# A change to a kernel

A Trainium2 kernel in raw Bass. Each change is traced through the code before it is run; then its result is given, and at the end why.

## The inputs

From the reference program:

~~~python
D_MODEL = 1024
BATCH = 1
SEQ = 256
DEPTH = 2
GRID_W = 64
CTX_LEN = 256
D_MIX = D_MODEL
HEAD_DIM = 64
ATT_W = D_MIX // 2
N_HEADS = ATT_W // HEAD_DIM
N_KV_HEADS = 2
GQA_GROUP = N_HEADS // N_KV_HEADS
KV_W = N_KV_HEADS * HEAD_DIM
CONV_W = D_MIX // 4
FOUR_W = D_MIX - ATT_W - CONV_W
FOUR_HEADS = 4
FOUR_HEAD_DIM = FOUR_W // FOUR_HEADS
CONV_K = 31
WINDOW = 128
BLOCK = 128
ROPE_BASE = 10000.0
EPS = 1e-6
NEG_INF = -1e30
SPLITS = (ATT_W, KV_W, KV_W, ATT_W, CONV_W, CONV_W, CONV_W, FOUR_W, FOUR_W)
IN_W = ATT_W + 2 * KV_W + ATT_W + 3 * CONV_W + 2 * FOUR_W
DEPTH_2 = 1
ROPE_THETA = 10000.0
RMS_EPS = 1e-6
Q_BLOCK = 128
A_HEADS = 8
A_KV_HEADS = 2
IDX_HEADS = 4
IDX_DIM = 64
TOPK_MAX = 256
B_PATTERNS = ((128, 1), (512, 4), (2048, 16))
B_N_GROUPS = 3
B_HEADS = 8
MEM_LEN = 256
M_HEADS = 4
M_HEAD_DIM = 128
BRANCH_WIDTH = 512
N_BRANCHES = 3
MOE_GROUPS = 4
EXPERTS_PER_GROUP = 4
N_EXPERTS = 16
MOE_TOPK = 2
EXPERT_HIDDEN = 512
IN_WIDTH = 6212
def setup_inputs(seed=0):
    out = dict(first_inputs(seed))
    for name, value in second_inputs(seed + 1).items():
        if name != "x":
            out[name + "_2"] = value
    return out
def setup_inputs(seed=0):
    import zlib
    import numpy as np
    out = dict(_drawn_inputs(seed))
    spreads = {}
    factors = {'attn_sink': 8.0,
     'conv_b': 3.333,
     'conv_ln_g': 4.75,
     'conv_ln_b': 3.989,
     'b_four': 4.503,
     'g_mem_2': 8.0,
     'b_gate_2': 2.725,
     'b_group_2': 29.84,
     'b_sub_2': 43.792,
     'g_final_2': 7.774,
     'g_ffn_2': 6.942}
    for name, (base, spread) in spreads.items():
        noise = np.random.default_rng([zlib.crc32(name.encode()), seed]).standard_normal(out[name].shape)
        drawn = base * np.exp(spread * noise) if base else spread * noise
        out[name] = jnp.asarray(drawn.astype(out[name].dtype))
    for name, factor in factors.items():
        out[name] = (out[name] * factor).astype(out[name].dtype)
    return out
~~~

## The kernel

This version passes the check below. Parts that the changes do not touch are left out, as marked.

~~~python
from contextlib import ExitStack
import numpy as np
import concourse.bass as bass
from concourse import mybir
ALU = mybir.AluOpType
ACT = mybir.ActivationFunctionType
AX = mybir.AxisListType
F32 = mybir.dt.float32
P = 128
D = 1024
KT = D // P
SEQ = 256
TT = SEQ // P
# ... lines 14 to 18 left out
N_EXP, EPG, TOPK = 16, 4, 64
NEG = -1e30
GONE = -3e38
EPS = 1e-6
CB, CA, KK, VV, QQ, FU, GA, GC, GF = 0, 2, 4, 5, 6, 10, 12, 16, 18
# ... lines 24 to 40 left out
ADA_BLOCKS = 4
ADA_CHUNKS = DEPTH * 6 // ADA_BLOCKS
FILLS = ([("gate", 0), ("gate", 1), ("ada", 1), ("gate", 2), ("gate", 3), ("ada", 2), ("gate", 4), ("gate", 5)],
# ... lines 44 to 50 left out
def fill_of(layer, what, x):
# ... lines 52 to 54 left out
    bank = 1 if what == "ada" or x == GATES - 1 else 0
    before = [fill_of(0, *f)[0] for f in FILLS[0][:n - ADA_BLOCKS] if (f[0] == "ada") == bank]
# ... lines 57 to 65 left out
PAIRS = N_EXP // 2
N_UNITS = BASE + PAIRS * PAIR_UNITS
PLACES, RING_AT = 22, 13
AGAIN = PAIR_UNITS * (PAIRS - 2) + PLACES
CAP = 64
PASSES = SEQ // CAP
EC = PASSES * N_EXP + 2
COL = {}
_n = 0
for _name, _w in [("c", 16), ("b_ada0", 24), ("b_ada1", 24), ("norm_g0", 8), ("norm_g1", 8), ("final_g", 8),
                  ("g_mix", 8), ("g_mem", 8), ("g_ffn", 8), ("b_gate", 24),
                  ("conv_w0", 62), ("conv_w1", 62), ("conv_b0", 2), ("conv_b1", 2), ("ln_g0", 2), ("ln_g1", 2),
                  ("ln_b0", 2), ("ln_b1", 2), ("b_four0", 2), ("b_four1", 2), ("sink", 16), ("b_route", 40),
                  ("eps", 1), ("eps_eps", 1)]:
    COL[_name] = (_n, _n + _w)
    _n += _w
N_COL = _n
# ... lines 83 to 89 stand in the diff
N_C0 = _n
C1 = {}
_n = 0
for _name, _w in [("cos", 256), ("sin", 256), ("dft0", 256), ("dft1", 256), ("bc", 128), ("bs", 128),
                  ("band0", 512), ("band1", 512)]:
    C1[_name] = (_n, _n + _w)
    _n += _w
N_C1 = _n
# ... lines 98 to 104 left out
def constants():
    f = np.float32
    c0, c1, c2 = np.zeros((P, N_C0), f), np.zeros((P, N_C1), f), np.zeros((P, N_C2), f)
    i = np.arange(P)
    c0[:, slice(*C0["ident"])] = np.eye(P)
    c0[:, slice(*C0["ones_d"])] = 1.0 / D
    c0[:, slice(*C0["ones_c"])] = 1.0 / CONV_W
    c0[:, slice(*C0["tri"])] = np.concatenate([(i[:, None] < i[None, :]), np.ones((P, P))], 1)
# ... lines 113 to 119 stand in the diff
        d = i % 32
        freq = f(10000.0) ** (-np.arange(half, dtype=f) / f(half))
        ang = (pos_of[d // half][:, tok].astype(f) * freq[d % half][:, None]).astype(f)
        c[:, slice(*table["cos"])] = np.cos(ang)
        c[:, slice(*table["sin"])] = np.sin(ang) * np.where(i % HD < 32, -1, 1)[:, None]
    rope(c1, C1, 16, np.stack([tok // 64, tok % 64]))
    rope(c2, C2, 32, tok[None])
# ... lines 127 to 147 left out
def build(nc, w_stream, ada_in, x_in, mem_in, cols_in, wfour_in, wsmall_in, c0_in, c1_in, c2_in, gf_in, mv_kept, mem_kept, rows, out):
    ctx = ExitStack()
    with ctx:
        def sb(name, shape):
            return ctx.enter_context(nc.sbuf_tensor(name, shape, F32))
        def sem(name):
            return ctx.enter_context(nc.semaphore(name))
        ring = sb("ring", [P, SLOTS, UNIT, KT * P])
        X = sb("X", [P, 2, KT, SEQ])
        H = sb("H", [P, 2, KT, SEQ])
        PR = sb("PR", [P, 2 * IN1, SEQ])
        UN = sb("UN", [P, 4352])
        Y = sb("Y", [P, 16, SEQ])
        NB = sb("NB", [P, 2048])
        RS, RI, SA = (NB[:, n:n + 512] for n in (0, 512, 1024))
        RT = NB[:, 1536:2048].rearrange("p (b n) -> p b n", b=2)
        MOD = sb("MOD", [P, DEPTH, ADA, 2])
        MODF = MOD.rearrange("p l t s -> p (l t) s")
# ... lines 166 to 173 left out
        SQ = sb("SQ", [P, 2, 512])
        c0 = sb("c0", [P, N_C0])
# ... lines 176 to 182 left out
        wsmall = sb("wsmall", [P, KT, 24])
        NP = ctx.enter_context(nc.sbuf_tensor("NP", [P, 3], mybir.dt.int32))
        IW = sb("IW", [P, TT, 8])
        M8 = sb("M8", [P, TT, 8])
        RO = sb("RO", [P, 192])
        warm = sb("warm", [P, 24])
        CM = sb("CM", [P, TT, N_EXP])
        RV = sb("RV", [P, 2, TT])
# ... lines 191 to 197 left out
        CV = UN[:, 1144:2168].rearrange("p (t s n) -> p t s n", t=2, s=2)
        FT = UN[:, 2168:3192].rearrange("p (t n) -> p t n", t=4)
        VT = UN[:, 3192:3704].rearrange("p (t n) -> p t n", t=4)
# ... lines 201 to 210 left out
        MA = X1[:, 512:1024].rearrange("p (t n) -> p t n", t=TT)
        RL = X1[:, 1024:2048].rearrange("p (h n) -> p h n", h=4)
# ... lines 213 to 219 left out
        SEL = E1[:, 5632:5888].rearrange("p (t n) -> p t n", t=TT)
        PX = E1[:, 5888:5888 + TT * EC].rearrange("p (t n) -> p t n", t=TT)
        MK1 = E1[:, 6032:6064].rearrange("p (t n) -> p t n", t=TT)
        CN = E1[:, 6064:6072]
        SW = X1[:, 0:256].rearrange("p (t n) -> p t n", t=TT)
        SWT = X1[:, 256:512]
        XT = H[:, 0, :, :].rearrange("p k n -> p (k n)").rearrange("p (t n) -> p t n", t=TT)
# ... lines 227 to 239 stand in the diff
        Y1, X0, H1 = (x.rearrange("p k n -> p (k n)") for x in (Y, X[:, 0, :, :], H[:, 1, :, :]))
        ASIDE = {
            0: MORE[:, 0:2048], 1: UN[:, 0:2048], 2: UN[:, 2048:4096], 3: SP[:, 0:2048], 4: SP[:, 2048:4096], 5: SP[:, 4096:6144],
            6: E1[:, 6144:8192], 7: E1[:, 8192:10240], 8: CW[:, 0:2048], 9: CW[:, 2048:4096], 10: X1[:, 0:2048],
            11: Y1[:, 0:2048], 12: Y1[:, 2048:4096], 19: H1[:, 0:2048], 20: NB[:, 0:2048], 21: X0[:, 0:2048]}
        aside_in = {n: sem(f"aside_in{n}") for n in ASIDE}
        ADA0 = [x.rearrange("p (k n) -> p k n", n=512) for x in (
            Y1[:, 0:2048], Y1[:, 2048:4096], *(E1[:, a:a + 2048] for a in range(0, 10240, 2048)), MORE[:, 0:2048])]
        ada_landed = [sem(f"ada_landed{b}") for b in range(ADA_BLOCKS)]
        mem_first, mem_scaled, first_ms, first_root, m_inverse, mod_ready, open_ready, open_taken, mv_stored, mv_in = (
            sem(n) for n in ("mem_first", "mem_scaled", "first_ms", "first_root", "m_inverse", "mod_ready", "open_ready",
                             "open_taken", "mv_stored", "mv_in"))
        unit_in = [sem(f"unit_in{i}") for i in range(SLOTS)]
        unit_free = sem("unit_free")
        def place_of(n):
            place = n % PLACES
# ... lines 256 to 259 left out
        cols_in_s, c0_in_s, consts_in, c2_in_s, out_s = (
            sem(n) for n in ("cols_in", "c0_in", "consts_in", "c2_in", "out_stored"))
        gains_made, gains_root, mem_root, mem_normed, mem_stored, keys_in, keys_ready, keys_taken = (
            sem(n) for n in ("gains_made", "gains_root", "mem_root", "mem_normed", "mem_stored", "keys_in", "keys_ready",
                             "keys_taken"))
        x_in_s = [sem("x_in_lo"), sem("x_in_hi")]
        lin_ready, lin_taken = sem("lin_ready"), sem("lin_taken")
        aux_ready, aux_taken = sem("aux_ready"), sem("aux_taken")
        scores_ready, scores_taken = sem("scores_ready"), sem("scores_taken")
        bias_ready, probs_ready, sink_in = (sem(n) for n in ("bias_ready", "probs_ready", "sink_in"))
        fill_ready, fill_taken, gates_act, gated = (sem(n) for n in ("fill_ready", "fill_taken", "gates_act", "gated"))
        probs_scaled, gates_in = sem("probs_scaled"), sem("gates_in")
        silu_c, sinks_ready, pads_ready = sem("silu_c"), sem("sinks_ready"), sem("pads_ready")
        sq_ready, sq_added = sem("sq_ready"), sem("sq_added")
        dve_step = sem("dve_step")
        roped, conv_done, conv_sq, conv_norm, conv_act, four_even, four_odd = (
            sem(n) for n in ("roped", "conv_done", "conv_sq", "conv_norm", "conv_act", "four_even", "four_odd"))
        idx_mask, merged, gains_ready = sem("idx_mask"), sem("merged"), sem("gains_ready")
        NORMS = ["l0", "l1", "fin1", "mix"]
        ffn_in, ffn_scale, tk_ready, tk_in = (sem(n) for n in ("ffn_in", "ffn_scale", "tk_ready", "tk_in"))
        normed = {n: sem(f"normed_{n}") for n in NORMS}
        shifted = {n: sem(f"shifted_{n}") for n in ("l0", "l1")}
# ... lines 282 to 287 stand in the diff
        summed, squared, f_scale, f_rms, finished, f_inverse, gained, finished_lo = (
            sem(n) for n in ("summed", "squared", "f_scale", "f_rms", "finished", "f_inverse", "gained", "finished_lo"))
        (e_first, e_third, e_silu, e_hidden, e_turned, e_hid_in, e_gathered, e_te_in, e_y, e_y_lo, e_y_hi, e_sel, e_sw,
         e_swt, e_swt_in, e_out, pairs_in) = (sem(n) for n in (
             "e_first", "e_third", "e_silu", "e_hidden", "e_turned", "e_hid_in", "e_gathered", "e_te_in", "e_y", "e_y_lo",
             "e_y_hi", "e_sel", "e_sw", "e_swt", "e_swt_in", "e_out", "pairs_in"))
        def col(name, i=0, n=1):
            a = COL[name][0] + i
            return cols[:, a:a + n]
        def t0(name):
            return c0[:, slice(*C0[name])]
# ... lines 299 to 305 left out
        def item(q, ks, mask, vs, bank, scale, sink=None, to=None, qs=None):
# ... lines 307 to 345 left out
        first, scored_first, n, extra = {}, {}, 0, 0
# ... lines 347 to 355 left out
        turn = {}
# ... lines 357 to 360 left out
        def _(pe):
            mm, tr = nc.tensor.matmul, nc.tensor.transpose
            at = {"lin": 0, "aux": 0, "block": 0, "sq": 0, "owed": 0, "open": 0}
            def lin_bank(key=None):
                n = at["lin"]
                if n >= 2:
                    pe.wait_ge(lin_taken, n - 1)
                at["lin"] += 1
                if key is not None:
                    turn[key] = n
                return lin[n % 2]
            def aux_bank(key=None):
                n = at["aux"]
                if n >= 2:
                    pe.wait_ge(aux_taken, n - 1)
                at["aux"] += 1
                if key is not None:
                    turn[key] = n
                return aux[n % 2]
            def frees(m):
                if at["owed"]:
                    at["owed"] -= 1
                    m.then_inc(unit_free, 1)
# ... lines 384 to 397 left out
            def product(dst, rhs, wait_k=None, order=range(KT)):
                w = block_of_weights()
                for n, k in enumerate(order):
                    if wait_k:
                        wait_k(n)
                    m = mm(dst, w[:, k, :], rhs(k), start=n == 0, stop=n == KT - 1)
                    if n < KT - 1:
                        frees(m)
                return m
# ... lines 407 to 455 left out
            def projected_out(key, rhs, n, wait_k, order=range(KT)):
                for t in range(KT):
                    bank = aux_bank((*key, t))
                    product(bank[:, 0:n], rhs, wait_k if t == 0 else None, order).then_inc(aux_ready, 1)
# ... lines 460 to 609 left out
            for layer in range(DEPTH):
                L = f"l{layer}"
                ns = 2 if layer == 0 else 1
                for t in TILES1[4:] if layer == 0 else TILES1:
                    both = layer == 0 or t == KK
# ... lines 615 to 695 left out
            pe.wait_ge(lin_taken, turn["bv", 2, 1] + 1)
            pe.wait_ge(mv_in, 16)
            pe.wait_ge(aux_taken, turn["turn", ("in2", AV)] + 1)
            pe.wait_ge(idx_mask, 1)
            def gate(t, b):
                bank = lin_bank(("gate", t, b))
                product(bank[:, 0:SEQ], lambda k: H[:, 0, k, :]).then_inc(lin_ready, 1)
            def early_gate(i):
                if i in GATE_STEPS:
                    n = GATES_FROM + GATE_STEPS.index(i)
                    pe.wait_ge(fill_taken, n - 1)
                    product(sc[:, n % 2, 512:512 + SEQ], lambda k: H[:, 0, k, :]).then_inc(fill_ready, 1)
            attention("abm", early_gate)
            for mp in range(4):
                for n in range(max(EARLY, 6 * mp), 6 * mp + 6):
                    gate(*divmod(n, 3))
                if mp == 0:
                    turn["prefetch"] = at["block"] // UNIT + SLOTS
                    attended("abm")
                for b in range(3):
                    w = block_of_weights()
                    for i in range(2):
                        bank = aux_bank(("branch", 2 * mp + i, b))
                        for k in range(4):
                            m = mm(bank[:, 0:SEQ], w[:, 4 * i + k, :], Y[:, 4 * b + k, :], start=k == 0, stop=k == 3)
# ... lines 721 to 764 stand in the diff
                        for tt in range(TT):
                            a = 4 * half + k
                            m = mm(sc[:, 0, a * P:(a + 1) * P], TK[:, tt, a * P:(a + 1) * P], SEL[:, tt, :],
                                   start=tt == 0, stop=tt == TT - 1)
                    m.then_inc(e_gathered, 1)
            pe.wait_ge(tk_in, TT)
            pe.wait_ge(e_sel, 1)
            gather()
            pe.wait_ge(aux_taken, at["aux"])
            pe.wait_ge(lin_taken, at["lin"])
            assert at["owed"] == 0
            def experts(i, late=0, last=False):
                def unit(j):
                    n = PAIR_UNITS * (i if isinstance(i, int) else PAIRS - 1 if last else PAIRS - 2) + j
                    w, landed, rounds = place_of(n)
                    if not last:
                        pe.wait_ge(landed, 16 * (rounds + late))
                    elif n < AGAIN:
                        pe.wait_ge(landed, 16 * rounds)
                    else:
                        pe.wait_ge(landed, 16 * (rounds - 1) + 16 * late)
# ... lines 786 to 791 stand in the diff
                                c = slice(x * CAP, (x + 1) * CAP)
                                m = mm(bank[c, :], left[:, k, c], w[:, k % 2 * 2 + x, :], start=k == 0, stop=k == n_k - 1)
                                if x == 0 or k % 2 == 0:
                                    frees(m)
                                elif k < n_k - 1:
                                    m.then_inc(unit_free, 1)
                        if between and j == 0:
# ... lines 799 to 806 stand in the diff
                    pe.wait_ge(e_sw, 1)
                    for tt in range(TT):
                        m = tr(sc[:, 1, tt * P:(tt + 1) * P], SW[:, tt, :], t0("ident"))
                    m.then_inc(e_swt, 1)
                else:
                    pe.wait_ge(e_sel, i + 2)
                    gather([0])
# ... lines 814 to 817 left out
                for k in range(4):
                    m = tr(aux[0][:, k * P:(k + 1) * P], HS[:, k * P:(k + 1) * P], t0("ident"))
# ... lines 820 to 844 left out
        def _(sp):
# ... lines 846 to 862 left out
            with sp.Fori(1, full) as r:
                for slot in range(SLOTS):
                    sp.wait_ge(unit_free, SLOTS * r + slot - SLOTS + 1)
                    load(SLOTS * r + slot, slot)
            for u in range(SLOTS * full, turn["prefetch"]):
                sp.wait_ge(unit_free, u - SLOTS + 1)
                load(u, u % SLOTS)
            sp.wait_ge(aux_ready, V_TURN[first["abm"] + len(STAGES["abm"]) - 1] + 1)
            for n in range(RING_AT - 2):
                sp.dma_start(ASIDE[n], w_stream[BASE + n].rearrange("p b n -> p (b n)")).then_inc(aside_in[n], 16)
            again = turn["prefetch"] // SLOTS + 1
            for u in range(turn["prefetch"], min(head, SLOTS * again)):
                sp.wait_ge(unit_free, u - SLOTS + 1)
                load(u, u % SLOTS)
            with sp.Fori(again, head // SLOTS) as r:
                for slot in range(SLOTS):
                    sp.wait_ge(unit_free, SLOTS * r + slot - SLOTS + 1)
                    load(SLOTS * r + slot, slot)
            def load_expert(u, n):
                w, landed, _ = place_of(n)
                src = w_stream[u] if isinstance(u, int) else w_stream[bass.ds(u, 1)].rearrange("u p b n -> (u p) b n")
                sp.dma_start(w.rearrange("p (b n) -> p b n", b=UNIT), src).then_inc(landed, 16)
            for u in range(head // SLOTS * SLOTS, head):
                sp.wait_ge(unit_free, u - SLOTS + 1)
                load(u, u % SLOTS)
            sp.wait_ge(aux_ready, turn["branch", KT - 1, 2] + 1)
            for n in (RING_AT - 2, RING_AT - 1):
                load_expert(BASE + n, n)
            for n in range(RING_AT, RING_AT + SLOTS):
                sp.wait_ge(unit_free, BASE + n - RING_AT - SLOTS + 1)
# ... lines 893 to 899 stand in the diff
            for n in range(PLACES, AGAIN):
                sp.wait_ge(unit_free, BASE + n - PLACES + 1)
                load_expert(BASE + n, n)
            sp.wait_ge(pairs_in, 1)
            last_pair = sp.value_load(NP[0:1, 1:2], min_val=PAIRS - 1, max_val=PAIRS * PASSES - 1)
            with sp.If(last_pair > PAIRS - 1):
                with sp.Fori(PAIRS - 1, last_pair) as i:
                    for j in range(PAIR_UNITS):
                        sp.wait_ge(unit_free, BASE + PAIR_UNITS * (i - 1) + j + 1)
                        load_expert(BASE + PAIR_UNITS * (i % PAIRS) + j, PAIR_UNITS * (PAIRS - 2) + j)
            for n in range(AGAIN, PAIRS * PAIR_UNITS):
                sp.wait_ge(unit_free, BASE + PAIR_UNITS * (last_pair - 1) + n - AGAIN + 1)
                load_expert(BASE + n, n)
            for tt in range(TT):
                sp.wait_ge(finished, tt + 1)
                sp.wait_ge(finished_lo, tt + 1)
                sp.dma_start(out[tt], XT[:, tt, :]).then_inc(out_s, 16)
            sp.wait_ge(out_s, TT * 16)
        @block.scalar
        def _(act):
            fn = nc.scalar.activation
            at = {"lin": 0, "sq": 0, "warm": 0}
            def take():
                n = at["lin"]
                at["lin"] += 1
                act.wait_ge(lin_ready, n + 1)
                return lin[n % 2]
            ropes = [0]
            def half_turned(bank):
# ... lines 929 to 932 left out
                for q in range(4):
                    r = q ^ 1
                    to = RT[32 * q:32 * q + 32, n % 2, :]
                    if len(bank.shape) == 3:
                        ins = fn(to.rearrange("p (two i) -> p two i", two=TT), bank[32 * r:32 * r + 32, :, :], ACT.Copy)
                    else:
                        ins = fn(to, bank[32 * r:32 * r + 32, 0:SEQ], ACT.Copy)
# ... lines 940 to 1044 left out
            for layer in range(DEPTH):
# ... lines 1046 to 1056 left out
                for t in TILES1:
# ... lines 1058 to 1062 left out
                    if t == GF + 1:
                        act.wait_ge(mv_stored, 16)
                        act.wait_ge(mem_stored, 16)
                        for s in range(2):
                            for tt in range(TT):
                                x, bank = s * TT + tt, take()
                                ins = fn(VT[:, x, :], bank[:, 0:P], ACT.Copy)
                                if s < ns:
                                    ins = fn(FT[:, x, :], bank[:, P:384], ACT.Copy)
# ... lines 1072 to 1084 left out
                    ins = fn(P1[:, t, 0:n, :], bank, ACT.Sigmoid if t < CA else ACT.Copy)
                    if t in ROPED1:
                        ins = half_turned(bank)
# ... lines 1088 to 1129 left out
            for t in range(IN2):
# ... lines 1131 to 1136 left out
                else:
# ... lines 1138 to 1140 left out
                    ins = fn(to, bank, ACT.Copy)
                    if t in ROPED2:
                        ins = half_turned(bank)
                    ins.then_inc(lin_taken, 1)
            def early_gate(i):
                if i in GATE_STEPS:
                    n = GATES_FROM + GATE_STEPS.index(i)
                    act.wait_ge(fill_ready, n + 1)
                    fn(GT(*divmod(n - GATES_FROM, 3)), sc[:, n % 2, 512:512 + SEQ], ACT.Copy).then_inc(fill_taken, 1)
            attention("abm", early_gate)
            act.wait_ge(fill_taken, GATES_FROM + EARLY)
            for t in range(KT):
                for b in range(3):
                    g = GT(t, b)
                    if 3 * t + b < EARLY:
                        fn(g, g, ACT.Sigmoid, bias=col("b_gate", b * KT + t)).then_inc(gates_in, 1)
                    else:
                        fn(g, take()[:, 0:SEQ], ACT.Sigmoid, bias=col("b_gate", b * KT + t)).then_inc(lin_taken, 1)
            warm_up(ACT.Sqrt)
            for k in range(KT):
                act.wait_ge(aux_taken, turn["out2", k] + 1)
                if k >= 2:
                    act.wait_ge(sq_added, (KT - 1) * at["sq"] + max(1, k - 2))
# ... lines 1164 to 1182 stand in the diff
                for half in halves:
                    act.wait_ge(e_gathered, 2 * n + half + 1)
                    fn(TE[:, 4 * half:4 * half + 4, :].rearrange("p k n -> p (k n)"), sc[:, 0, half * 512:(half + 1) * 512],
                       ACT.Copy).then_inc(e_te_in, 1)
            gathered(0)
            def experts(i, last=False):
                act.wait_ge(e_first, i + 1)
                fn(SG, lin[0][:, :], ACT.Silu).then_inc(e_silu, 1)
# ... lines 1191 to 1193 left out
                fn(HT.rearrange("p k n -> p (k n)"), aux[0][:, :], ACT.Copy).then_inc(e_hid_in, 1)
# ... lines 1195 to 1198 left out
                fn(YS[:, 0:512], aux[1][:, :], ACT.Copy).then_inc(e_y_lo, 1)
# ... lines 1200 to 1208 left out
            fn(YS[:, 512:1024], aux[0][:, :], ACT.Copy).then_inc(e_y_hi, 1)
# ... lines 1210 to 1245 left out
        def _(dve):
            v = nc.vector
            at = {"aux": 0, "step": 0, "sq": 0}
            def step(ins):
                at["step"] += 1
                ins.then_inc(dve_step, 1)
                return at["step"]
            def after(n):
                dve.wait_ge(dve_step, n)
            def take(key=None):
                n = at["aux"]
                assert key is None or turn[key] == n, (key, turn[key], n)
                at["aux"] += 1
                dve.wait_ge(aux_ready, n + 1)
                return aux[n % 2]
# ... lines 1261 to 1285 left out
            def modulation(chunk):
                bank = take(("mod", chunk)).rearrange("p (c j s) -> p c j s", c=4, j=ADA_BLOCKS)
                tiles = slice(16 * chunk, 16 * (chunk + 1))
                for s in range(2):
                    ins = v.tensor_tensor(MODF[:, tiles, s].rearrange("p (j c) -> p c j", c=4), bank[:, :, :, s],
# ... lines 1291 to 1364 left out
            for layer in range(DEPTH):
# ... lines 1366 to 1408 left out
                def conv(n_taps):
                    for _ in range(min(n_taps, len(taps))):
# ... lines 1411 to 1413 left out
                        if k == 0:
                            ins = v.tensor_scalar(CV[:, t, 0:ns, :], u, w, col(f"conv_b{layer}", t), ALU.mult, ALU.add)
                        else:
                            ins = v.scalar_tensor_tensor(out=CV[:, t, 0:ns, :], in0=u, scalar=w, in1=CV[:, t, 0:ns, :],
# ... lines 1418 to 1430 left out
                for t in range(2):
                    ins = v.tensor_tensor(CV[:, t, 0:ns, :], CV[:, t, 0:ns, :], bank[:, 0:n].rearrange("p (s n) -> p s n", s=ns), ALU.subtract)
                ins.then_inc(aux_taken, 1)
                dve.wait_ge(aux_taken, at["aux"])
                for t in range(2):
                    ins = v.tensor_tensor(SQ[:, t, 0:n].rearrange("p (s n) -> p s n", s=ns), CV[:, t, 0:ns, :], CV[:, t, 0:ns, :], ALU.mult)
# ... lines 1437 to 1446 left out
                def conv_normed():
                    dve.wait_ge(lin_taken, turn[L, "var"] + 1)
                    after(step(v.reciprocal(RI[:, 0:n], RS[:, 0:n])))
                    for t in range(2):
                        ins = v.tensor_tensor(CV[:, t, 0:ns, :], CV[:, t, 0:ns, :], RI[:, 0:n].rearrange("p (s n) -> p s n", s=ns), ALU.mult)
# ... lines 1452 to 1471 left out
                for t in range(KT):
                    bank = take((L, "out", t))
                    for s in range(ns):
                        ins = v.scalar_tensor_tensor(out=X[:, s, t, :], in0=bank[:, s * SEQ:(s + 1) * SEQ],
# ... lines 1476 to 1489 left out
            for t in range(IN2):
# ... lines 1491 to 1495 left out
                    v.tensor_copy(AVT[:, :, :], take(("turn", ("in2", AV)))[:, 0:SEQ].rearrange("p (t n) -> p t n", t=TT)).then_inc(aux_taken, 1)
# ... lines 1497 to 1499 left out
                if t == BQ + 1:
                    rounds = []
                    for tt in range(TT):
# ... lines 1503 to 1505 left out
                        for h in range(4):
                            a = h % 2 * 512 + h // 2 * w
                            ins = v.tensor_scalar(RL[:, h, 0:w], sc[:, s % 2, a:a + w], 0.0, IW[:, tt, h:h + 1], ALU.max, ALU.mult)
# ... lines 1509 to 1521 left out
                if t == BQ + 1 + TOPK // 8:
                    for tt in range(TT):
                        w = P * (tt + 1)
                        after(step(v.tensor_scalar(MA[:, tt, 0:w], DS[:, tt, 0:w], GONE, NEG, ALU.not_equal, ALU.mult)))
                        ins = v.tensor_tensor(MA[:, tt, 0:w], MA[:, tt, 0:w], t2(f"causal{tt}"), ALU.add)
                        if tt == 0:
                            step(ins)
                    ins.then_inc(idx_mask, 1)
                    dve.wait_ge(idx_mask, 1)
            attention("abm")
            for mp in range(4):
                for b in range(3):
                    for t in (2 * mp, 2 * mp + 1):
                        if 3 * t + b >= EARLY:
                            dve.wait_ge(lin_taken, turn["gate", t, b] + 1)
# ... lines 1537 to 1539 left out
                        v.tensor_tensor(g, take(("branch", t, b))[:, 0:SEQ], g, ALU.mult).then_inc(aux_taken, 1)
                dve.wait_ge(aux_taken, at["aux"])
                for t in (2 * mp, 2 * mp + 1):
                    n = step(v.tensor_tensor(GT(t, 0), GT(t, 0), GT(t, 1), ALU.add))
                after(n)
                for t in (2 * mp, 2 * mp + 1):
                    v.tensor_tensor(H[:, 1, t, :], GT(t, 0), GT(t, 2), ALU.add).then_inc(merged, 1)
            def link(ins):
                after(step(ins))
            dve.wait_ge(merged, KT)
            step(v.memset(PX[:, :, :], -1.0))
            v.memset(CX[:, :, :], 0.0).then_inc(rows_stored, 1)
            for t in range(KT):
                v.tensor_tensor(X[:, 0, t, :], take(("out2", t))[:, 0:SEQ], X[:, 0, t, :], ALU.add).then_inc(aux_taken, 1)
# ... lines 1554 to 1605 stand in the diff
                link(v.tensor_copy(CX[:, :, c], CM[:, :, :]))
            def slots(dst, n, weight, done):
                for tt in range(TT):
                    for x in range(2):
                        w = CX[:, tt, bass.ds(2 * n + x, 1)] if weight else None
# ... lines 1611 to 1624 stand in the diff
            flat, by_tile = "p t n -> p (t n)", "p (t n) -> p t n"
            place, taken, cm = (x.rearrange(flat) for x in (RF["place"], MK1, CM))
            link(v.tensor_scalar(RW[:, 0, :], place, float(CAP), None, ALU.is_gt))
            for n in range(2, PASSES):
                link(v.scalar_tensor_tensor(out=RW[:, n - 1, :], in0=place, scalar=float(CAP * n), in1=RW[:, n - 2, :],
                                            op0=ALU.is_gt, op1=ALU.add))
            link(v.scalar_tensor_tensor(out=RW[:, 3, :], in0=RW[:, PASSES - 2, :], scalar=float(CAP * (N_EXP - 1)), in1=place,
                                        op0=ALU.mult, op1=ALU.add))
            link(v.tensor_tensor(RW[:, 3, :], RW[:, 3, :], t0("first_row"), ALU.add))
            link(v.tensor_tensor(RW[:, 3, :], RW[:, 3, :], taken, ALU.mult))
# ... lines 1635 to 1717 left out
def kernel(**inputs):
# ... lines 1719 to 1746 left out
    first = [np.concatenate([a["w_ada"][0][:, m * D + 256 * b:m * D + 256 * b + 256] for m in range(2)], 1) for b in range(ADA_BLOCKS)]
# ... lines 1748 to 1761 left out
    for e in range(0, N_EXP, 2):
        w1, w3, w2 = (a[name][0, e:e + 2] for name in ("w1_2", "w3_2", "w2_2"))
# ... lines 1764 to 1771 left out
    for name, key in (("g_mix", "g_mix_2"), ("g_mem", "g_mem_2"), ("g_ffn", "g_ffn_2"), ("b_gate", "b_gate_2")):
# ... lines 1773 to 1782 left out
    b_route = np.concatenate([a["b_group_2"][0], a["b_sub_2"][0].reshape(16)])
    put("b_route", np.broadcast_to(np.tile(b_route, 2)[None], (P, 40)))
# ... lines 1785 to 1791 left out
    c0, c1, c2 = constants()
# ... lines 1793 to 1807 left out
~~~

## The check

Each version is built for the chip and then run in the instruction-level simulator with its race detector on. The run must end, and the outputs must be finite and agree with the reference within bounds. A version can fail by a data race, a semaphore race, a deadlock, NaN or inf, wrong values, a read of memory that it has not written, or a refusal by the build. The simulator fills memory that was never written with NaN and refuses most reads of bytes that still belong to an earlier tile. The race detector takes semaphore waits and drains, with what follows from them, as order. Queue order serves between TensorE's matmuls and transposes, except in the row-tile case below; on another engine it does not order a compute instruction's write after an earlier compute instruction's read, whatever the distance. It also counts as data races, when nothing orders them, two engines on one PSUM bank and 32-partition quadrant, reads included; two matmuls from different row tiles of one tiling mode into one bank and quadrant; and two Pool instructions in which different Q7 cores both read or both write the same 16 partitions, the cores being counted from each operand's start partition. A wait on an engine's compute instruction covers its earlier compute instructions. Most reads of SBUF or PSUM bytes last written under another tensor's name are refused, padding included.

## Change 1, to the kernel above

~~~diff
--- before.py
+++ after.py
@@ -83,7 +83,7 @@
 C0 = {}
 _n = 0
 for _name, _w in [("ident", 128), ("ones_d", 128), ("ones_c", 128), ("tri", 256), ("iota", CAP), ("caps", PASSES - 1), ("fold", 2),
-                  ("restart", 8),
+                  ("restart", 4 * EPG * TT),
                   ("first_row", 32)]:
     C0[_name] = (_n, _n + _w)
     _n += _w
@@ -113,7 +113,7 @@
     c0[:, slice(*C0["iota"])] = np.arange(CAP)
     c0[:, slice(*C0["caps"])] = CAP * np.arange(1, PASSES)
     c0[:, slice(*C0["fold"])] = i[:, None] % 32 == np.arange(2)
-    c0[:, slice(*C0["restart"])] = np.arange(8) % EPG > 0
+    c0[:, slice(*C0["restart"])] = np.arange(4 * EPG * TT) % EPG > 0
     c0[:, slice(*C0["first_row"])] = np.tile(CAP * np.arange(N_EXP) - 1, TT)
     tok = np.arange(SEQ)
     def rope(c, table, half, pos_of):
@@ -227,13 +227,15 @@
         YG = [Y.rearrange("p t n -> p (t n)")[:, q * D:(q + 1) * D] for q in range(4)]
         XG = YG[2].rearrange("p (t n) -> p t n", t=TT)
         GAIN = SQ.rearrange("p b n -> p (b n)")
-        RF, n = {}, 0
-        for name, w in (("logits", 20), ("of_group", 16), ("place", 16), ("d", 5), ("e", 5), ("group", 4), ("sub", 4),
-                        ("first", 4), ("rest", 4), ("second", 4), ("is_max", 4), ("count", 4), ("top_g", 1), ("top_1", 1),
-                        ("top_2", 1), ("sum", 1), ("w1", 1), ("w2", 1)):
-            RF[name] = RO[:, n:n + TT * w].rearrange("p (t n) -> p t n", t=TT)
-            n += TT * w
-        RF["of_group"] = RF["of_group"].rearrange("p t (g e) -> p t g e", g=4)
+        RF = {}
+        for whole, tiles in ((RO, (("logits", 20), ("place", 16), ("weight1", 16), ("weight2", 16), ("d", 5), ("e", 5), ("gap", 4),
+                                   ("group", 4), ("is_top_g", 4), ("count_g", 4), ("top_g", 1), ("sum", 1))),
+                             (UN[:, 4096:4352], (("is_top", 16), ("count", 16), ("first", 16), ("rest", 16), ("second", 16),
+                                                 ("both", 16), ("top_1", 4), ("top_2", 4), ("w1", 1), ("w2", 1)))):
+            n = 0
+            for name, w in tiles:
+                RF[name] = whole[:, n:n + TT * w].rearrange("p (t n) -> p t n", t=TT)
+                n += TT * w
         lin = [ctx.enter_context(nc.psum_tensor(f"lin{i}", [P, 512], F32)) for i in range(2)]
         aux = [ctx.enter_context(nc.psum_tensor(f"aux{i}", [P, 512], F32)) for i in range(2)]
         sc = ctx.enter_context(nc.psum_tensor("sc", [P, 2, 1024], F32))
@@ -282,6 +284,7 @@
         four_ready, four_taken = sem("four_ready"), sem("four_taken")
         shifted_x, sc_zeroed = sem("shifted_x"), sem("sc_zeroed")
         route_a, route_b, places_from = sem("route_logits"), sem("route_exp"), sem("places_from")
+        ffn_ms, ffn_root, logits_taken, ranks_ready = (sem(n) for n in ("ffn_ms", "ffn_root", "logits_taken", "ranks_ready"))
         rows_cleared, rows_in, rows_stored, gain_in, shares_in = (
             sem(n) for n in ("rows_cleared", "rows_in", "rows_stored", "gain_in", "shares_in"))
         row_in = [sem(f"row_in{q}") for q in range(4)]
@@ -721,44 +724,58 @@
                             if k < 3:
                                 frees(m)
                         m.then_inc(aux_ready, 1)
-            projected_out(("out2",), lambda k: H[:, 1, k, :], SEQ, lambda n: pe.wait_ge(merged, n + 1))
+            logits = [lin_bank(("logits", tt)) for tt in range(TT)]
+            def logits_step(k):
+                pe.wait_ge(ffn_in, k + 1)
+                for tt in range(TT):
+                    m = mm(logits[tt][:, 0:20], H[:, 0, k, tt * P:(tt + 1) * P], wsmall[:, k, 0:20], start=k == 0, stop=k == KT - 1)
+                    if k == KT - 1:
+                        m.then_inc(lin_ready, 1)
+                return m
+            for t in range(KT):
+                bank = aux_bank(("out2", t))
+                product(bank[:, 0:SEQ], lambda k: H[:, 1, k, :],
+                        (lambda n: pe.wait_ge(merged, n + 1)) if t == 0 else None).then_inc(aux_ready, 1)
+                if t >= 2:
+                    logits_step(t - 2)
             at["owed"] = 1
+            frees(logits_step(KT - 2))
+            logits_step(KT - 1)
+            at["sq"] += 1
+            pe.wait_ge(sq_added, (KT - 1) * at["sq"])
+            for x in range(TT):
+                m = mm(sc[:, 1, x:x + 1], SA[:, x * P:(x + 1) * P], t0("ones_d")[:, 0:1], start=True, stop=True)
+            m.then_inc(ffn_ms, 1)
+            def blank():
+                mm(aux[turn["out2", KT - 1] % 2][:, 0:256], t0("ident"), t0("tri"), start=True, stop=True)
             for tt in range(TT):
-                bank = aux_bank(("logits", tt))
-                for k in range(KT):
-                    pe.wait_ge(ffn_in, k + 1)
-                    m = mm(bank[:, 0:20], H[:, 0, k, tt * P:(tt + 1) * P], wsmall[:, k, 0:20], start=k == 0, stop=k == KT - 1)
-                    if tt + k == 0:
-                        frees(m)
-                m.then_inc(aux_ready, 1)
-                if tt == 0:
-                    bank = lin_bank("ffn")
-                    at["sq"] += 1
-                    pe.wait_ge(sq_added, (KT - 1) * at["sq"])
-                    for x in range(TT):
-                        m = mm(bank[:, x:x + 1], SA[:, x * P:(x + 1) * P], t0("ones_d")[:, 0:1], start=True, stop=True)
-                    m.then_inc(lin_ready, 1)
-            for tt in range(TT):
+                if tt:
+                    pe.wait_ge(ffn_root, 1)
                 for k in range(KT):
                     m = tr(sc[:, tt, k * P:(k + 1) * P], H[:, 0, k, tt * P:(tt + 1) * P], t0("ident"))
                 m.then_inc(tk_ready, 1)
+            pe.wait_ge(aux_taken, turn["out2", KT - 1] + 1)
+            blank()
             def residual(tt):
                 for half in range(2):
                     bank = lin_bank()
                     for k in range(4):
                         m = tr(bank[:, k * P:(k + 1) * P], X[:, 0, 4 * half + k, tt * P:(tt + 1) * P], t0("ident"))
                     m.then_inc(lin_ready, 1)
+            pe.wait_ge(lin_taken, turn["logits", 0])
+            pe.wait_ge(logits_taken, TT)
             residual(0)
             pe.wait_ge(places_from, 1)
             bank = aux_bank("places")
             one, before = t0("tri")[:, P:2 * P], t0("tri")[:, 0:P]
-            mm(bank[:, 0:16], before, MK1[:, 0, :], start=True, stop=True)
-            mm(bank[:, 16:32], before, MK1[:, 1, :], start=True, stop=False)
-            mm(bank[:, 16:32], one, MK1[:, 0, :], start=False, stop=True)
-            mm(bank[:, 32:48], one, MK1[:, 0, :], start=True, stop=False)
-            mm(bank[:, 32:48], one, MK1[:, 1, :], start=False, stop=True).then_inc(aux_ready, 1)
+            mm(bank[:, 0:32], before, MK1.rearrange("p t n -> p (t n)"), start=True, stop=False)
+            mm(bank[:, 16:32], one, MK1[:, 0, :], start=False, stop=True, skip_group_check=True).then_inc(ranks_ready, 1)
+            for tt in range(TT):
+                m = mm(bank[:, 32:48], one, MK1[:, tt, :], start=tt == 0, stop=tt == 1, skip_group_check=True)
+            m.then_inc(aux_ready, 1)
             residual(1)
             turn["residual"] = at["lin"]
+            blank()
             def gather(halves=(0, 1)):
                 for half in halves:
                     for k in range(4):
@@ -786,6 +803,8 @@
                     return w.rearrange("p (k n) -> p k n", n=512)
                 def both(bank, left, n_k, j0, done, between=None):
                     for j in range(n_k // 2):
+                        if done is e_first and j % 2 == 0:
+                            pe.wait_ge(e_te_in, 2 * i + j // 2 + 1)
                         w = unit(j0 + j)
                         for k in (2 * j, 2 * j + 1):
                             for x in range(2):
@@ -799,8 +818,6 @@
                             between()
                     at["owed"] += 1
                     m.then_inc(done, 1)
-                for half in range(2):
-                    pe.wait_ge(e_te_in, 2 * i + half + 1)
                 both(lin[0], TE, KT, 0, e_first)
                 both(lin[1], TE, KT, 4, e_third)
                 if last:
@@ -893,7 +910,7 @@
                 load_expert(BASE + n, n)
             sp.wait_ge(aux_ready, turn["out2", KT - 1] + 1)
             load_expert(BASE + PLACES - 3, PLACES - 3)
-            sp.wait_ge(lin_ready, turn["ffn"] + 1)
+            sp.wait_ge(ffn_ms, 1)
             load_expert(BASE + PLACES - 2, PLACES - 2)
             sp.wait_ge(lin_ready, turn["residual"])
             load_expert(BASE + PLACES - 1, PLACES - 1)
@@ -1164,19 +1181,22 @@
                 fn(SQ[:, k % 2, 0:SEQ], X[:, 0, k, :], ACT.Square).then_inc(sq_ready, 1)
                 fn(H[:, 0, k, :], X[:, 0, k, :], ACT.Copy, scale=col("g_ffn", k)).then_inc(ffn_in, 1)
             at["sq"] += 1
-            fn(RV[:, 0, :], take()[:, 0:TT], ACT.Sqrt, bias=col("eps")).then_inc(lin_taken, 1)
+            act.wait_ge(ffn_ms, 1)
+            fn(RV[:, 0, :], sc[:, 1, 0:TT], ACT.Sqrt, bias=col("eps")).then_inc(ffn_root, 1)
             warm_up(ACT.Exp)
             act.wait_ge(ffn_scale, 1)
             for tt in range(TT):
                 act.wait_ge(tk_ready, tt + 1)
                 fn(TK[:, tt, :], sc[:, tt, :], ACT.Copy, scale=RV[:, 1, tt:tt + 1]).then_inc(tk_in, 1)
-            act.wait_ge(route_a, 1)
-            fn(RF["e"], RF["d"], ACT.Exp).then_inc(route_b, 1)
             act.dma_start(GAIN, gf_in).then_inc(gain_in, 16)
             act.wait_ge(rows_cleared, 16 * (PASSES * PAIRS // 4 - 1))
+            at["lin"] += TT
             for tt in range(TT):
                 for half in range(2):
                     fn(XT[:, tt, half * 512:(half + 1) * 512], take()[:, :], ACT.Copy).then_inc(lin_taken, 1)
+                if tt == 0:
+                    act.wait_ge(route_a, 1)
+                    fn(RF["e"], RF["d"], ACT.Exp).then_inc(route_b, 1)
             act.wait_ge(pairs_in, 1)
             last_pair = act.value_load(NP[0:1, 1:2], min_val=PAIRS - 1, max_val=PAIRS * PASSES - 1)
             def gathered(n, halves=(0, 1)):
@@ -1554,52 +1574,85 @@
                 add_squares([t - 1], 1)
             add_squares([KT - 1], 1)
             dve.wait_ge(aux_taken, at["aux"])
-            dve.wait_ge(lin_taken, turn["ffn"] + 1)
+            dve.wait_ge(ffn_root, 1)
             v.reciprocal(RV[:, 1, :], RV[:, 0, :]).then_inc(ffn_scale, 1)
             dve.wait_ge(ffn_scale, 1)
+            dve.wait_ge(lin_ready, turn["logits", TT - 1] + 1)
             for tt in range(TT):
-                v.scalar_tensor_tensor(out=RF["logits"][:, tt, :], in0=take(("logits", tt))[:, 0:20], scalar=RV[:, 1, tt:tt + 1],
-                                       in1=col("b_route", 0, 20), op0=ALU.mult, op1=ALU.add).then_inc(aux_taken, 1)
+                v.scalar_tensor_tensor(out=RF["logits"][:, tt, :], in0=lin[turn["logits", tt] % 2][:, 0:20], scalar=RV[:, 1, tt:tt + 1],
+                                       in1=col("b_route", 0, 20), op0=ALU.mult, op1=ALU.add).then_inc(logits_taken, 1)
+            dve.wait_ge(logits_taken, TT)
+            four, each, flat = [P, TT, 4], [P, TT, 4, EPG], "p t n -> p (t n)"
+            def by_group(x):
+                return x.rearrange("p t (g e) -> p t g e", g=4)
+            def over_group(x):
+                return x.rearrange("p t (g o) -> p t g o", o=1).broadcast_to(each)
+            groups, subs = RF["logits"][:, :, 0:4], by_group(RF["logits"][:, :, 4:20])
+            is_top, r_rest = (by_group(RF[name]) for name in ("is_top", "rest"))
+            restart, count = t0("restart"), RF["count"].rearrange(flat)
+            n_s = step(v.tensor_reduce(RF["top_1"], subs, AX.X, ALU.max))
+            n_g = step(v.tensor_reduce(RF["top_g"], groups, AX.X, ALU.max))
+            after(n_s)
+            n_s = step(v.tensor_tensor(is_top, subs, over_group(RF["top_1"]), ALU.is_ge))
+            after(n_g)
+            n_g = step(v.tensor_tensor(RF["is_top_g"], groups, RF["top_g"].broadcast_to(four), ALU.is_ge))
+            after(n_s)
+            n_s = step(v.tensor_tensor_scan(count, restart, RF["is_top"].rearrange(flat), 0.0, ALU.mult, ALU.add))
+            after(n_g)
+            n_g = step(v.tensor_tensor_scan(RF["count_g"].rearrange(flat), restart[:, 0:4 * TT], RF["is_top_g"].rearrange(flat), 0.0,
+                                            ALU.mult, ALU.add))
+            after(n_s)
+            n_s = step(v.scalar_tensor_tensor(out=RF["first"].rearrange(flat), in0=count, scalar=1.0, in1=RF["is_top"].rearrange(flat),
+                                              op0=ALU.is_le, op1=ALU.mult))
+            after(n_g)
+            n_g = step(v.scalar_tensor_tensor(out=RF["group"], in0=RF["count_g"], scalar=1.0, in1=RF["is_top_g"], op0=ALU.is_le, op1=ALU.mult))
+            after(n_s)
+            n_s = step(v.scalar_tensor_tensor(out=RF["rest"], in0=RF["first"], scalar=NEG, in1=RF["logits"][:, :, 4:20], op0=ALU.mult, op1=ALU.add))
+            step(v.tensor_tensor(RF["d"][:, :, 0:4], groups, RF["top_g"].broadcast_to(four), ALU.subtract))
+            after(n_s)
+            link(v.tensor_reduce(RF["top_2"], r_rest, AX.X, ALU.max))
+            n_s = step(v.tensor_tensor(is_top, r_rest, over_group(RF["top_2"]), ALU.is_ge))
+            n_g = step(v.tensor_tensor(RF["gap"], RF["top_2"], RF["top_1"], ALU.subtract))
+            after(n_s)
+            n_s = step(v.tensor_tensor_scan(count, restart, RF["is_top"].rearrange(flat), 0.0, ALU.mult, ALU.add))
+            after(n_g)
+            n_g = step(v.tensor_tensor(RF["gap"], RF["gap"], RF["group"], ALU.mult))
+            after(n_s)
+            n_s = step(v.scalar_tensor_tensor(out=RF["second"].rearrange(flat), in0=count, scalar=1.0, in1=RF["is_top"].rearrange(flat),
+                                              op0=ALU.is_le, op1=ALU.mult))
+            after(n_g)
+            v.tensor_reduce(RF["d"][:, :, 4:5], RF["gap"], AX.X, ALU.add).then_inc(route_a, 1)
+            after(n_s)
+            link(v.tensor_tensor(RF["both"], RF["first"], RF["second"], ALU.add))
+            v.tensor_tensor(by_group(MK1), by_group(RF["both"]), over_group(RF["group"]), ALU.mult).then_inc(places_from, 1)
+            dve.wait_ge(places_from, 1)
+            bank = aux[turn["places"] % 2]
+            dve.wait_ge(ranks_ready, 1)
+            link(v.scalar_tensor_tensor(out=RF["place"], in0=bank[:, 0:32].rearrange("p (t n) -> p t n", t=TT), scalar=1.0,
+                                        in1=MK1, op0=ALU.add, op1=ALU.mult))
+            for tt in range(TT):
+                for x in range(2):
+                    ins = v.tensor_scalar(SEL[:, tt, x * CAP:(x + 1) * CAP], t0("iota"), 1.0, RF["place"][:, tt, x:x + 1], ALU.add, ALU.is_equal)
+            ins.then_inc(e_sel, 1)
+            assert turn["places"] == at["aux"]
+            take("places")
+            v.tensor_reduce(CN[:, 0:1], bank[:, 32:48], AX.X, ALU.max).then_inc(aux_taken, 1)
             dve.wait_ge(aux_taken, at["aux"])
-            four = [P, TT, 4]
-            def first_max(out_, x, top):
-                link(v.tensor_reduce(top, x, AX.X, ALU.max))
-                link(v.tensor_tensor(RF["is_max"], x, top.broadcast_to(four), ALU.is_ge))
-                flat = "p t n -> p (t n)"
-                link(v.tensor_tensor_scan(RF["count"].rearrange(flat), t0("restart"), RF["is_max"].rearrange(flat), 0.0,
-                                          ALU.mult, ALU.add))
-                link(v.scalar_tensor_tensor(out=out_, in0=RF["count"], scalar=1.0, in1=RF["is_max"], op0=ALU.is_le, op1=ALU.mult))
-            groups = RF["logits"][:, :, 0:4]
-            subs = RF["logits"][:, :, 4:20].rearrange("p t (g e) -> p t g e", g=4)
-            first_max(RF["group"], groups, RF["top_g"])
-            step(v.tensor_tensor(RF["d"][:, :, 0:4], groups, RF["top_g"].broadcast_to(four), ALU.subtract))
-            link(v.tensor_tensor(RF["of_group"], subs, RF["group"].rearrange("p t (g o) -> p t g o", o=1).broadcast_to([P, TT, 4, 4]),
-                                 ALU.mult))
-            link(v.tensor_reduce(RF["sub"], RF["of_group"].rearrange("p t g e -> p t e g"), AX.X, ALU.add))
-            first_max(RF["first"], RF["sub"], RF["top_1"])
-            link(v.scalar_tensor_tensor(out=RF["rest"], in0=RF["first"], scalar=NEG, in1=RF["sub"], op0=ALU.mult, op1=ALU.add))
-            first_max(RF["second"], RF["rest"], RF["top_2"])
-            v.tensor_tensor(RF["d"][:, :, 4:5], RF["top_2"], RF["top_1"], ALU.subtract).then_inc(route_a, 1)
+            link(v.tensor_scalar(CN[:, 1:PASSES], t0("caps"), CN[:, 0:1], float(PAIRS), ALU.is_lt, ALU.mult))
+            link(v.tensor_reduce(CN[:, 4:5], CN[:, 1:PASSES], AX.X, ALU.add))
+            step(v.tensor_scalar(NP[:, 0:1], CN[:, 4:5], float(PAIRS), None, ALU.add))
+            step(v.tensor_scalar(NP[:, 2:3], CN[:, 4:5], 1.0, None, ALU.add))
+            v.tensor_scalar(NP[:, 1:2], CN[:, 4:5], float(PAIRS - 1), None, ALU.add).then_inc(pairs_in, 1)
             dve.wait_ge(route_b, 1)
             e2 = RF["e"][:, :, 4:5]
             link(v.tensor_reduce(RF["sum"], RF["e"][:, :, 0:4], AX.X, ALU.add))
             link(v.scalar_tensor_tensor(out=RF["sum"], in0=e2, scalar=1.0, in1=RF["sum"], op0=ALU.add, op1=ALU.mult))
             link(v.reciprocal(RF["w1"], RF["sum"]))
-            step(v.tensor_tensor(RF["first"], RF["first"], RF["w1"].broadcast_to(four), ALU.mult))
+            step(v.tensor_tensor(RF["weight1"], RF["first"], RF["w1"].broadcast_to([P, TT, N_EXP]), ALU.mult))
             link(v.tensor_tensor(RF["w2"], RF["w1"], e2, ALU.mult))
-            link(v.tensor_tensor(RF["second"], RF["second"], RF["w2"].broadcast_to(four), ALU.mult))
-            link(v.tensor_tensor(RF["first"], RF["first"], RF["second"], ALU.add))
-            link(v.tensor_tensor(CM.rearrange("p t (g e) -> p t g e", g=4),
-                                 RF["group"].rearrange("p t (g o) -> p t g o", o=1).broadcast_to([P, TT, 4, 4]),
-                                 RF["first"].rearrange("p t (o e) -> p t o e", o=1).broadcast_to([P, TT, 4, 4]), ALU.mult))
-            v.tensor_scalar(MK1.rearrange("p t n -> p (t n)"), CM.rearrange("p t n -> p (t n)"), 0.0, None,
-                            ALU.is_gt).then_inc(places_from, 1)
-            bank = take("places")
-            dve.wait_ge(places_from, 1)
-            step(v.tensor_reduce(CN[:, 0:1], bank[:, 32:48], AX.X, ALU.max))
-            v.scalar_tensor_tensor(out=RF["place"], in0=bank[:, 0:32].rearrange("p (t n) -> p t n", t=TT), scalar=1.0,
-                                   in1=MK1, op0=ALU.add, op1=ALU.mult).then_inc(aux_taken, 1)
-            dve.wait_ge(aux_taken, at["aux"])
+            link(v.tensor_tensor(RF["weight2"], RF["second"], RF["w2"].broadcast_to([P, TT, N_EXP]), ALU.mult))
+            link(v.tensor_tensor(RF["both"], RF["weight1"], RF["weight2"], ALU.add))
+            link(v.tensor_tensor(by_group(CM), by_group(RF["both"]), over_group(RF["group"]), ALU.mult))
             def places(n):
                 c = slice(N_EXP * n, N_EXP * (n + 1))
                 step(v.tensor_scalar(PX[:, :, c], RF["place"], float(-1 - CAP * n), None, ALU.add))
@@ -1611,14 +1664,7 @@
                         ins = v.tensor_scalar(dst[:, tt, x * CAP:(x + 1) * CAP], t0("iota"), PX[:, tt, bass.ds(2 * n + x, 1)], w,
                                               ALU.is_equal, *([ALU.mult] if weight else []))
                 ins.then_inc(done, 1)
-            places(0)
-            slots(SEL, 0, False, e_sel)
-            link(v.tensor_scalar(CN[:, 1:PASSES], t0("caps"), CN[:, 0:1], float(PAIRS), ALU.is_lt, ALU.mult))
-            link(v.tensor_reduce(CN[:, 4:5], CN[:, 1:PASSES], AX.X, ALU.add))
-            step(v.tensor_scalar(NP[:, 0:1], CN[:, 4:5], float(PAIRS), None, ALU.add))
-            step(v.tensor_scalar(NP[:, 2:3], CN[:, 4:5], 1.0, None, ALU.add))
-            v.tensor_scalar(NP[:, 1:2], CN[:, 4:5], float(PAIRS - 1), None, ALU.add).then_inc(pairs_in, 1)
-            for n in range(1, PASSES):
+            for n in range(PASSES):
                 places(n)
             dve.wait_ge(pairs_in, 1)
             last_pair = dve.value_load(NP[0:1, 1:2], min_val=PAIRS - 1, max_val=PAIRS * PASSES - 1)
~~~

### Trace

1. Hunks in order.
 - `restart` widens from 8 to `4 * EPG * TT` = 32 columns of `c0`; its values follow.
 - `RF` is split over `RO` and `UN[:, 4096:4352]`, with new names.
 - New semaphores: `ffn_ms`, `ffn_root`, `logits_taken`, `ranks_ready`.
 - PE: logits move from aux to two lin banks and interleave with `out2`. The mean square moves to `sc[:, 1, 0:2]`. `blank()` is added, and the places matmuls are regrouped.
 - PE experts: the `e_te_in` waits move inside `both`.
 - SP: the wait on `turn["ffn"]` becomes `ffn_ms`.
 - ACT: the root reads `sc` and raises `ffn_root`; `at["lin"] += TT`; the Exp moves after residual tile 0.
 - DVE: routing is rewritten over 16 experts, SEL is made directly from `place`, CN/NP come earlier, and `places` runs from 0.

2. Does `restart` cover the scans? `count` flattened is 2*16 = 32 columns, and `restart` has 32, with zero at every fourth. The group scan takes `restart[:, 0:8]`. Both lengths match.

3. Do the RF slices fit? RO holds 20+16+16+16+5+5+4+4+4+4+1+1 = 96, times 2 = 192, exactly `RO`'s width. The UN part holds 96+4+4+1+1 = 106, times 2 = 212, within 256. `ASIDE[2]` ends at 4096, so that SP load does not touch the new area. Other users of UN above 4096 are in left-out lines.

4. Logits accumulation. Let N be the lin index of `("logits", 0)`. `lin_bank` waits for `lin_taken >= N-1`, then for `>= N`. ACT raises `lin_taken` once for each gate in lin, so the count reaches N. Each logits bank has its own start at k=0, in separate tensors, so neither clears the other's bits. The intervening `out2` products go to aux.
 - At t=2, `logits_step(0)` waits for `ffn_in >= 1`, which ACT gives after DVE takes out2 tile 0. At t=7, step 5 waits for `ffn_in >= 6`. ACT for k=5 needs out2 tile 5, already issued. No cycle arises here.
 - `frees(logits_step(KT - 2))` attaches to the k=6 matmul, which carries no other increment. Only k=7 raises `lin_ready`, to N+1 and N+2.

5. Mean square. PE waits for `sq_added`, writes `sc[:, 1, 0:2]` and raises `ffn_ms`. ACT waits on that, reads, and raises `ffn_root`. The tt=0 transposes use `sc[:, 0]`, other banks; tt=1 first waits for `ffn_root`. Since 1024 fp32 are two 2 KiB banks, the separation is real.

6. Who counts the logits banks as taken? DVE reads both with `.then_inc(logits_taken, 1)`. ACT executes only `at["lin"] += TT`, a Python counter with no instruction. The old ACT instruction that raised `lin_taken` for `ffn` is gone. Thus after the logits, `lin_taken` stays at N while PE's `at["lin"]` is N+2. Does `lin_bank` know of this difference?
 - Before `residual(0)`, PE waits for `lin_taken >= turn["logits", 0]` = N, and `logits_taken >= 2`. Both can be met.
 - The first `lin_bank()` in `residual(0)` has n = N+2. Its printed body runs `pe.wait_ge(lin_taken, n - 1)`, that is N+1.
 - The next increment of `lin_taken` is ACT's XT copy. Its `take()` has n = N+2 and waits for `lin_ready >= N+3`.
 - `lin_ready` is at N+2; N+3 comes only from the residual transposes behind PE's wait. PE waits for ACT and ACT waits for PE.

7. Could an uncounted increment make up the missing one? The printed uses treat `lin_taken` as bank index + 1: `turn["gate", t, b] + 1`, `turn["bv", 2, 1] + 1`, and the take function pairs index n with `lin_ready` n+1. An extra increment would let `lin_bank`'s n-1 wait pass before the bank's previous reader in the passing version, making that wait unsafe. Early gates raise `gates_in`, not `lin_taken`. DVE's new lines never raise `lin_taken`. The deficit stands. The later `pe.wait_ge(lin_taken, at["lin"])` would be short by two as well.

8. Could DVE free them? DVE finishes the logits and the choice up to `places_from`, then waits for `ranks_ready`, which PE raises after `residual(0)`. DVE thus joins the wait. SP waits for `lin_ready >= turn["residual"]` and later `unit_free`, neither of which raises `lin_taken`. Nothing breaks the cycle.

9. Places bank, behind that point. PE raises `ranks_ready` on the `bank[:, 16:32]` matmul, then issues two more into `bank[:, 32:48]` of the same bank. DVE, after `dve.wait_ge(ranks_ready, 1)`, reads `bank[:, 0:32]`. Nothing orders that read against the two count matmuls. The PSUM page of the Trainium skill makes TensorE write against VectorE read on one bank and quadrant a collision at any columns. This is a second fault, a data race, reached only if PE gets past `residual(0)`.
 - The sums there are right: columns 16:32 add before the count's start clears the bank's bits, and bits are cleared without the data.

10. `blank()` writes the bank of out2 tile 7 after its `aux_taken` wait. Places has the next aux index, so the other parity; the second `blank()` does not touch the places bank.

11. Routing values. `first` marks each group's top expert, `rest` lowers it by 1e30, and `second` marks the next. `gap` times the chosen group, summed, gives `d` column 4 = top_2 - top_1. Multiplying by `group` restores the old choice. `place` is rank+1 for a taken expert and 0 otherwise; `iota + 1 == place` selects rank = iota, as before.

12. Experts waits. `both` for `e_first` waits at j=0 for `2i+1` and at j=2 for `2i+2`; TE tiles 0-3 are the first half and 4-7 the second. `e_third` follows in PE order.

13. Weighing. The circular wait between PE's `lin_bank()` in `residual(0)` and ACT's first XT `take()` occurs on every schedule and precedes the places bank. The shared places bank would be a race if reached, and ranks second. The forecast is that the run stops with engines waiting for each other.

Verdict before the run: it deadlocks (chance of passing: 3 in 100).

### Result

The version deadlocked.

~~~text
DeadlockException: Deadlock detected!
simulate(): machine quiescent with 38 timeline(s) still parked — deadlock:
  core 0 I-2898: parked on SemWait { wait: SyncWait { sync_type: semaphore, id: 153, ant_name: Some("lin_taken"), wait_mode: sem_ge_imm, wait_value: Some(188), wait_reg: None }, receive_overhead_ns: 29 }
  core 0 I-3850: parked on SemWait { wait: SyncWait { sync_type: semaphore, id: 152, ant_name: Some("lin_ready"), wait_mode: sem_ge_imm, wait_value: Some(193), wait_reg: None }, receive_overhead_ns: 0 }
  core 0 I-5403: parked on SemWait { wait: SyncWait { sync_type: semaphore, id: 152, ant_name: Some("lin_ready"), wait_mode: sem_ge_imm, wait_value: Some(190), wait_reg: None }, receive_overhead_ns: 8 }
[cut]
~~~

## Why change 1 failed

Another version passed the same check. Against the failing version (the hunks that bear on the fault; one other is left out):

~~~diff
--- before.py
+++ after.py
@@ -284,7 +284,8 @@
         four_ready, four_taken = sem("four_ready"), sem("four_taken")
         shifted_x, sc_zeroed = sem("shifted_x"), sem("sc_zeroed")
         route_a, route_b, places_from = sem("route_logits"), sem("route_exp"), sem("places_from")
-        ffn_ms, ffn_root, logits_taken, ranks_ready = (sem(n) for n in ("ffn_ms", "ffn_root", "logits_taken", "ranks_ready"))
+        ffn_ms, ffn_root, logits_ready, logits_taken = (
+            sem(n) for n in ("ffn_ms", "ffn_root", "logits_ready", "logits_taken"))
         rows_cleared, rows_in, rows_stored, gain_in, shares_in = (
             sem(n) for n in ("rows_cleared", "rows_in", "rows_stored", "gain_in", "shares_in"))
         row_in = [sem(f"row_in{q}") for q in range(4)]
@@ -724,14 +725,14 @@
                             if k < 3:
                                 frees(m)
                         m.then_inc(aux_ready, 1)
-            logits = [lin_bank(("logits", tt)) for tt in range(TT)]
             def logits_step(k):
                 pe.wait_ge(ffn_in, k + 1)
                 for tt in range(TT):
-                    m = mm(logits[tt][:, 0:20], H[:, 0, k, tt * P:(tt + 1) * P], wsmall[:, k, 0:20], start=k == 0, stop=k == KT - 1)
+                    m = mm(lin[tt][:, 0:20], H[:, 0, k, tt * P:(tt + 1) * P], wsmall[:, k, 0:20], start=k == 0, stop=k == KT - 1)
                     if k == KT - 1:
-                        m.then_inc(lin_ready, 1)
+                        m.then_inc(logits_ready, 1)
                 return m
+            pe.wait_ge(lin_taken, at["lin"])
             for t in range(KT):
                 bank = aux_bank(("out2", t))
                 product(bank[:, 0:SEQ], lambda k: H[:, 1, k, :],
@@ -755,27 +756,29 @@
                     m = tr(sc[:, tt, k * P:(k + 1) * P], H[:, 0, k, tt * P:(tt + 1) * P], t0("ident"))
                 m.then_inc(tk_ready, 1)
             pe.wait_ge(aux_taken, turn["out2", KT - 1] + 1)
-            blank()
+            blank(("out2", KT - 1))
             def residual(tt):
                 for half in range(2):
                     bank = lin_bank()
                     for k in range(4):
                         m = tr(bank[:, k * P:(k + 1) * P], X[:, 0, 4 * half + k, tt * P:(tt + 1) * P], t0("ident"))
                     m.then_inc(lin_ready, 1)
-            pe.wait_ge(lin_taken, turn["logits", 0])
             pe.wait_ge(logits_taken, TT)
             residual(0)
             pe.wait_ge(places_from, 1)
             bank = aux_bank("places")
             one, before = t0("tri")[:, P:2 * P], t0("tri")[:, 0:P]
-            mm(bank[:, 0:32], before, MK1.rearrange("p t n -> p (t n)"), start=True, stop=False)
-            mm(bank[:, 16:32], one, MK1[:, 0, :], start=False, stop=True, skip_group_check=True).then_inc(ranks_ready, 1)
+            mm(bank[:, 0:16], before, MK1[:, 0, :], start=True, stop=True)
+            mm(bank[:, 16:32], before, MK1[:, 1, :], start=True, stop=False)
+            mm(bank[:, 16:32], one, MK1[:, 0, :], start=False, stop=True).then_inc(aux_ready, 1)
+            bank = aux_bank("counts")
             for tt in range(TT):
-                m = mm(bank[:, 32:48], one, MK1[:, tt, :], start=tt == 0, stop=tt == 1, skip_group_check=True)
+                m = mm(bank[:, 0:16], one, MK1[:, tt, :], start=tt == 0, stop=tt == 1)
             m.then_inc(aux_ready, 1)
             residual(1)
             turn["residual"] = at["lin"]
-            blank()
+            pe.wait_ge(aux_taken, turn["places"] + 1)
+            blank("places")
             def gather(halves=(0, 1)):
                 for half in halves:
                     for k in range(4):
@@ -1190,7 +1193,6 @@
                 fn(TK[:, tt, :], sc[:, tt, :], ACT.Copy, scale=RV[:, 1, tt:tt + 1]).then_inc(tk_in, 1)
             act.dma_start(GAIN, gf_in).then_inc(gain_in, 16)
             act.wait_ge(rows_cleared, 16 * (PASSES * PAIRS // 4 - 1))
-            at["lin"] += TT
             for tt in range(TT):
                 for half in range(2):
                     fn(XT[:, tt, half * 512:(half + 1) * 512], take()[:, :], ACT.Copy).then_inc(lin_taken, 1)
@@ -1577,9 +1579,9 @@
             dve.wait_ge(ffn_root, 1)
             v.reciprocal(RV[:, 1, :], RV[:, 0, :]).then_inc(ffn_scale, 1)
             dve.wait_ge(ffn_scale, 1)
-            dve.wait_ge(lin_ready, turn["logits", TT - 1] + 1)
+            dve.wait_ge(logits_ready, TT)
             for tt in range(TT):
-                v.scalar_tensor_tensor(out=RF["logits"][:, tt, :], in0=lin[turn["logits", tt] % 2][:, 0:20], scalar=RV[:, 1, tt:tt + 1],
+                v.scalar_tensor_tensor(out=RF["logits"][:, tt, :], in0=lin[tt][:, 0:20], scalar=RV[:, 1, tt:tt + 1],
                                        in1=col("b_route", 0, 20), op0=ALU.mult, op1=ALU.add).then_inc(logits_taken, 1)
             dve.wait_ge(logits_taken, TT)
             four, each, flat = [P, TT, 4], [P, TT, 4, EPG], "p t n -> p (t n)"
@@ -1626,17 +1628,14 @@
             link(v.tensor_tensor(RF["both"], RF["first"], RF["second"], ALU.add))
             v.tensor_tensor(by_group(MK1), by_group(RF["both"]), over_group(RF["group"]), ALU.mult).then_inc(places_from, 1)
             dve.wait_ge(places_from, 1)
-            bank = aux[turn["places"] % 2]
-            dve.wait_ge(ranks_ready, 1)
-            link(v.scalar_tensor_tensor(out=RF["place"], in0=bank[:, 0:32].rearrange("p (t n) -> p t n", t=TT), scalar=1.0,
-                                        in1=MK1, op0=ALU.add, op1=ALU.mult))
+            v.scalar_tensor_tensor(out=RF["place"], in0=take("places")[:, 0:32].rearrange("p (t n) -> p t n", t=TT), scalar=1.0,
+                                   in1=MK1, op0=ALU.add, op1=ALU.mult).then_inc(aux_taken, 1)
+            dve.wait_ge(aux_taken, at["aux"])
             for tt in range(TT):
                 for x in range(2):
                     ins = v.tensor_scalar(SEL[:, tt, x * CAP:(x + 1) * CAP], t0("iota"), 1.0, RF["place"][:, tt, x:x + 1], ALU.add, ALU.is_equal)
             ins.then_inc(e_sel, 1)
-            assert turn["places"] == at["aux"]
-            take("places")
-            v.tensor_reduce(CN[:, 0:1], bank[:, 32:48], AX.X, ALU.max).then_inc(aux_taken, 1)
+            v.tensor_reduce(CN[:, 0:1], take("counts")[:, 0:16], AX.X, ALU.max).then_inc(aux_taken, 1)
             dve.wait_ge(aux_taken, at["aux"])
             link(v.tensor_scalar(CN[:, 1:PASSES], t0("caps"), CN[:, 0:1], float(PAIRS), ALU.is_lt, ALU.mult))
             link(v.tensor_reduce(CN[:, 4:5], CN[:, 1:PASSES], AX.X, ALU.add))
~~~

PE reserves two turns with `logits = [lin_bank(("logits", tt)) for tt in range(TT)]`. DVE empties those banks with `.then_inc(logits_taken, 1)`, and ACT only runs `at["lin"] += TT`, which emits nothing. `lin_taken` therefore never counts the two turns.

Let N be the first logits turn. The first `lin_bank()` in `residual(0)` has n = N+2 and runs `pe.wait_ge(lin_taken, n - 1)`. The message's 188 gives N = 187, so the count stays at 187. ACT's first XT `take()` waits for `lin_ready` 190 = N+3, which only the residual transposes behind PE's wait can give. The wait for 193 is likely SP's `turn["residual"]`, 189 + 4. The message names no engines, so I-2898 as PE and I-5403 as ACT are likely.

The repair cures it. The logits leave the turn count, use `lin[tt]` and signal `logits_ready`. `pe.wait_ge(lin_taken, at["lin"])` protects the earlier readers, `logits_taken` protects the logits, and ACT's jump goes.

The deciding rule comes from the code: a turn counter works only if every turn that a later wait counts raises its semaphore. A chip would hang too, since the debugging page of the Trainium skill names unsatisfiable semaphore waits as a cause of hangs.

The trace in hindsight. The forecast was right. Step 6 decided it: N+1 and N+3 are the message's 188 and 190. Step 8's SP wait fits 193. Step 4's claim that the count reaches N rested partly on left-out takers; the parked wait for 188 agrees with it. Step 3 left other users of `UN` above 4096 open, and the passing version keeps that layout, which settles it for the simulator.

Step 9's race, DVE reading `bank[:, 0:32]` while PE writes `bank[:, 32:48]`, was not run. The passing version does not have it: `aux_bank("counts")` puts the counts in the other aux bank, and the ranks are read after the last rank matmul into theirs; `blank("places")` follows only behind the wait on `aux_taken`.

To carry over. When a change hands a bank from one reader to another under a new semaphore, check that the old turn semaphore is still raised for each reserved turn, because a bumped Python counter raises nothing. If a semaphore is raised between matmuls into one PSUM bank, check for later writes there beside its reader.
